# A change to a kernel

A Trainium2 kernel in raw Bass. Each change is traced through the code before it is run; then its result is given, and at the end why.

## The inputs

From the reference program:

~~~python
D_MODEL = 1024
BATCH = 1
SEQ = 256
DEPTH = 1
D_MIX = D_MODEL
ATT_HEADS = 8
HEAD_DIM = 64
D_ATT = ATT_HEADS * HEAD_DIM
CONV_GROUPS = 8
D_CONV = D_MIX - D_ATT
CONV_WIDTH = 31
Q_BLOCK = 128
N_EXPERTS = 32
TOP_K = 4
D_FF = 1024
SWIGLU_LIMIT = 7.0
SWIGLU_ALPHA = 1.702
RMS_EPS = 1e-6
LN_EPS = 1e-5
MASK_VALUE = -1e30
D_IN = 3 * D_ATT + ATT_HEADS + 2 * D_CONV
kernel_name = "hybrid_fox_conformer_moe_layer"
_drawn_inputs = setup_inputs
def setup_inputs(seed: int = 0) -> dict:
    key = jax.random.key(seed)
    ks = jax.random.split(key, 20)
    f32 = jnp.float32
    nrm = lambda k, shape, s: jax.random.normal(k, shape, f32) * s
    return {
        "x": nrm(ks[0], (BATCH, SEQ, D_MODEL), 1.0),
        "norm_mix_g": 1.0 + nrm(ks[1], (D_MODEL,), 0.02),
        "w_in": nrm(ks[2], (D_MODEL, D_IN), D_MODEL ** -0.5),
        "b_f": jax.random.uniform(ks[3], (ATT_HEADS,), f32, 1.0, 5.0),
        "b_glu": nrm(ks[4], (2 * D_CONV,), 0.02),
        "w_dw": nrm(ks[5], (CONV_WIDTH, D_CONV), CONV_WIDTH ** -0.5),
        "b_dw": nrm(ks[6], (D_CONV,), 0.02),
        "ln_g": 1.0 + nrm(ks[7], (D_CONV,), 0.02),
        "ln_b": nrm(ks[8], (D_CONV,), 0.02),
        "w_out": nrm(ks[9], (D_MIX, D_MODEL), D_MIX ** -0.5),
        "norm_ffn_g": 1.0 + nrm(ks[10], (D_MODEL,), 0.02),
        "w_router": nrm(ks[11], (D_MODEL, N_EXPERTS), D_MODEL ** -0.5),
        "b_router": nrm(ks[12], (N_EXPERTS,), 0.01),
        "w_gu": nrm(ks[13], (N_EXPERTS, D_MODEL, 2 * D_FF), D_MODEL ** -0.5),
        "b_gu": nrm(ks[14], (N_EXPERTS, 2 * D_FF), 0.02),
        "w_down": nrm(ks[15], (N_EXPERTS, D_FF, D_MODEL), D_FF ** -0.5),
        "b_down": nrm(ks[16], (N_EXPERTS, D_MODEL), 0.02),
        "norm_final_g": 1.0 + nrm(ks[17], (D_MODEL,), 0.02),
    }
def setup_inputs(seed=0):
    import zlib
    import numpy as np
    out = dict(_drawn_inputs(seed))
    spreads = {}
    factors = {'b_gu': 5.555, 'b_down': 6.379, 'norm_final_g': 2.869}
    for name, (base, spread) in spreads.items():
        noise = np.random.default_rng([zlib.crc32(name.encode()), seed]).standard_normal(out[name].shape)
        drawn = base * np.exp(spread * noise) if base else spread * noise
        out[name] = __import__('jax').numpy.asarray(drawn.astype(out[name].dtype))
    for name, factor in factors.items():
        out[name] = (out[name] * factor).astype(out[name].dtype)
    return out
~~~

## The kernel

This version passes the check below. Parts that the changes do not touch are left out, as marked.

~~~python
from contextlib import ExitStack
import concourse.bass as bass
import numpy as np
from concourse import mybir
F32 = mybir.dt.float32
BF16 = mybir.dt.bfloat16
I32 = mybir.dt.int32
U32 = mybir.dt.uint32
ALU = mybir.AluOpType
ACT = mybir.ActivationFunctionType
AX = mybir.AxisListType
P = 128
# ... lines 13 to 19 left out
SLOTS = 21
SLOT = 2048
CAP = 64
def hybrid_layer(nc, x, norm_mix_g, w_in, b_f, b_glu, w_dw, b_dw, ln_g, ln_b, w_out, norm_ffn_g,
                 w_router, b_router, w_gu, b_gu, w_down, b_down, norm_final_g, out):
    _, SEQ, D = x.shape
# ... lines 26 to 32 left out
    TB = SEQ // P
# ... lines 34 to 41 left out
    PIECES = ["glu_a", "glu_g", "q", "k", "v", "out_conv", "out_att"]
    PIECE_COLS = {"q": 0, "k": D_ATT, "v": 2 * D_ATT,
                  "glu_a": 3 * D_ATT + HEADS, "glu_g": 3 * D_ATT + HEADS + D_CONV}
    F_COL = 3 * D_ATT
    FIRST_PIECE = SLOTS - 1 - 2 * len(PIECES)
    UP_CHUNKS, DOWN_CHUNKS = KB, FB // 2
    CHUNKS = UP_CHUNKS + DOWN_CHUNKS
    assert FIRST_PIECE == 6
    UNROLL = next(u for u in range(1, E + 1) if u * CHUNKS % SLOTS == 0)
    LOOP_FROM = E % UNROLL
    LOOPS = E // UNROLL
    ROUNDS = UNROLL * CHUNKS // SLOTS
    def slot_of(e, i):
        return (CHUNKS * e + i) % SLOTS
    def uses_of(e, i):
        s = slot_of(e, i)
        piece_before = FIRST_PIECE <= s < SLOTS - 1 and (s - FIRST_PIECE) % 2 == 0
        return int(piece_before) + (CHUNKS * e + i) // SLOTS + 1
    GROUPS = [(0, [0, 1, 2, 3]), (0, [4, 5, 6, 7])] + [(1, [h, h + 1]) for h in range(0, HEADS, 2)]
    with ExitStack() as ctx:
        def sb(name, shape, dt):
            return ctx.enter_context(nc.sbuf_tensor(name, shape, dt))
        def sem(name):
            return ctx.enter_context(nc.semaphore(name))
        ring = sb("ring", [P, (SLOTS - 1) * SLOT], F32)
        region_q = sb("region_q", [P, 2048], F32)
# ... lines 68 to 73 left out
        hn = region_q[:, :].rearrange("p (t d) -> p t d", t=TB)
        gate_h, sig_h, up_h = (region_q[:, 512 * n:512 * (n + 1)] for n in range(3))
        result = hn
# ... lines 77 to 83 left out
        act_t_flat, y_sb, scatter_flat = (region_x[:, 512 * n:512 * (n + 1)] for n in (1, 2, 3))
        act_t = act_t_flat.rearrange("p (j n) -> p j n", j=4)
        scatter_sb = scatter_flat.rearrange("p (j n) -> p j n", j=4)
        bdown_sb = region_x[:, 512:1536]
        v_sb = region_m[:, 0:1024].rearrange("p (s n) -> p s n", s=TB)
        u_pad = region_m[:, 1024:1024 + CB * (SEQ + PAD)].rearrange("p (c t) -> p c t", c=CB)
        ln_tmp = region_m[:, 1024:2048].rearrange("p (c t) -> p c t", c=CB)
        conv_y = region_m[:, CONV_Y:CONV_Y + 1024].rearrange("p (c t) -> p c t", c=CB)
        att_y = region_m[:, CONV_Y + 1024:CONV_Y + 2048].rearrange("p (c t) -> p c t", c=CB)
# ... lines 93 to 105 stand in the diff
        ident_b = sb("ident_b", [P, P], BF16)
        causal = sb("causal", [P, P], BF16)
        upto = sb("upto", [P, P], BF16)
        ones_b = sb("ones_b", [P, P], BF16)
        mean_w = sb("mean_w", [P, P], F32)
        count = sb("count", [P, SEQ], F32)
        expert_no = sb("expert_no", [P, E], F32)
        cols = sb("cols", [P, 36], F32)
# ... lines 114 to 119 left out
        stat = sb("stat", [P, 16], F32)
# ... lines 121 to 143 left out
        resid = ctx.enter_context(nc.psum_tensor("resid", [P, TB, D], F32))
# ... lines 145 to 147 left out
        x_in = [sem(f"x_in{t}") for t in range(TB)]
        vecs_in, dw_in, wf_in, bf_in = sem("vecs_in"), sem("dw_in"), sem("wf_in"), sem("bf_in")
        bgu_in, router_in, final_gain_in = sem("bgu_in"), sem("router_in"), sem("final_gain_in")
        x_again_in, bdown_in, decay_in, result_out = sem("x_again_in"), sem("bdown_in"), sem("decay_in"), sem("result_out")
        slot_full = [sem(f"slot_full{s}") for s in range(SLOTS)]
        slots_used = sem("slots_used")
        ident_step, ident_ready, consts_step, consts_ready = sem("ident_step"), sem("ident_ready"), sem("consts_step"), sem("consts_ready")
        count_step, count_ready, aug_zeroed = sem("count_step"), sem("count_ready"), sem("aug_zeroed")
        bias_sel_ready, bgu_cast, bgu_rest, pads_ready, moe_zeroed = sem("bias_sel_ready"), sem("bgu_cast"), sem("bgu_rest"), sem("pads_ready"), sem("moe_zeroed")
        x_squared, x_mean, x_root, x_scale, xn_ready = sem("x_squared"), sem("x_mean"), sem("x_root"), sem("x_scale"), sem("xn_ready")
        vecs_turned, cols_ready, xn_turned, xnt_ready, x_added = sem("vecs_turned"), sem("cols_ready"), sem("xn_turned"), sem("xnt_ready"), sem("x_added")
        proj_done, proj_copied, u_ready = sem("proj_done"), sem("proj_copied"), sem("u_ready")
        tap_done, fg_step, decay_exp, decay_ready = sem("tap_done"), sem("fg_step"), sem("decay_exp"), sem("decay_ready")
        mean_done, centred, squared, var_done, var_ready, root_ready = sem("mean_done"), sem("centred"), sem("squared"), sem("var_done"), sem("var_ready"), sem("root_ready")
        ln_step, normed, swish_sig, conv_ready = sem("ln_step"), sem("normed"), sem("swish_sig"), sem("conv_ready")
        scores_done, max_step, max_ready, exp_done, sum_step, probs_ready = sem("scores_done"), sem("max_step"), sem("max_ready"), sem("exp_done"), sem("sum_step"), sem("probs_ready")
        probs_turned, probs_t_ready, att_done, att_copied = sem("probs_turned"), sem("probs_t_ready"), sem("att_done"), sem("att_copied")
        conv_added, h_done, h_copied, h_squared, h_mean, h_root, h_scale = sem("conv_added"), sem("h_done"), sem("h_copied"), sem("h_squared"), sem("h_mean"), sem("h_root"), sem("h_scale")
        h1_copied, hn_ready, h_turned, ht_ready = sem("h1_copied"), sem("hn_ready"), sem("h_turned"), sem("ht_ready")
        part_act, part_dve, part_pool = sem("part_act"), sem("part_dve"), sem("part_pool")
        logits_done, logits_t_ready, logits_turned = sem("logits_done"), sem("logits_t_ready"), sem("logits_turned")
        top_step, top_diff, top_exp, gates_ready, chosen_ready = sem("top_step"), sem("top_diff"), sem("top_exp"), sem("gates_ready"), sem("chosen_ready")
        places_done, gates_turned, gates_t_ready, place_ready, over_ready = sem("places_done"), sem("gates_turned"), sem("gates_t_ready"), sem("place_ready"), sem("over_ready")
        select_ready, gathered, tok_t_ready = sem("select_ready"), sem("gathered"), sem("tok_t_ready")
        weighted_ready, weighted_turned, scatter_ready = sem("weighted_ready"), sem("weighted_turned"), sem("scatter_ready")
        gate_clamped, up_clamped, sig_ready, glu_ready, act_ready = sem("gate_clamped"), sem("up_clamped"), sem("sig_ready"), sem("glu_ready"), sem("act_ready")
        act_turned, act_t_ready, y_ready, scattered = sem("act_turned"), sem("act_t_ready"), sem("y_ready"), sem("scattered")
        o_squared, o_mean, o_root, o_scale, result_ready = sem("o_squared"), sem("o_mean"), sem("o_root"), sem("o_scale"), sem("result_ready")
        BANK_OF = {n: (n - 1) % 4 for n in range(1, 10)} | {10: 1, 11: 3}
        MEAN_BANK = VAR_BANK = 0
        HT_BANKS = ((1, 2), (0, 1))
        LOGITS_BANK, CHOICE_BANK = 3, 2
        def first_slot(name):
            return FIRST_PIECE + 2 * PIECES.index(name)
        def piece(name):
            s = first_slot(name)
            view = ring[:, s * SLOT:(s + 2) * SLOT]
            return view.rearrange("p (k n) -> p k n", k=4 if name.startswith("out") else KB)
        def chunk(s):
            return ring[:, s * SLOT:(s + 1) * SLOT] if s < SLOTS - 1 else region_k[:, :]
# ... lines 188 to 209 left out
        def _(sp):
            for t in range(TB):
                sp.dma_start(x_sb[:, t, :], x[0, t * P:(t + 1) * P, :]).then_inc(x_in[t], 16)
            at = 0
            for vec, n in ((norm_mix_g, KB), (b_glu, 2 * CB), (b_dw, CB), (ln_g, CB), (ln_b, CB), (norm_ffn_g, KB)):
                sp.dma_start(vec_rows[at:at + n, :], vec.rearrange("(a p) -> a p", p=P)).then_inc(vecs_in, 16)
                at += n
            sp.dma_start(dw_rows, w_dw).then_inc(dw_in, 16)
            for name in PIECES:
# ... lines 219 to 225 left out
                sp.dma_start(piece(name), src).then_inc(slot_full[s], 16)
                if name == "glu_g":
                    src = b_gu.rearrange("(e g) (u h n) -> g u e h n", g=2, u=2, h=2)
                    for part in range(3):
                        for g in range(2):
                            for u in range(2):
                                c = (2 * g + u) * HALF
                                sp.dma_start(bgu_raw[32 * part:32 * part + 32, c:c + HALF], src[g, u]).then_inc(bgu_in, 16)
# ... lines 234 to 240 stand in the diff
                else:
                    j = 2 * (i - UP_CHUNKS)
                    src = w_down[e, j * P:(j + 2) * P, :].rearrange("(b p) n -> p b n", p=P)
                    sp.dma_start(chunk(s).rearrange("p (b n) -> p b n", b=2), src).then_inc(slot_full[s], 16)
            def expert(e, k, turn):
                for i in range(CHUNKS):
# ... lines 247 to 257 stand in the diff
                sp.wait_ge(slots_used, o * CHUNKS + CHUNKS * E)
                for i in range(CHUNKS):
                    load_chunk(e, i, slot_of(E, i))
            extras(sp, extra)
            for t in range(TB):
                sp.wait_ge(result_ready, t + 1)
                sp.dma_start(out[0, t * P:(t + 1) * P, :], result[:, t, :]).then_inc(result_out, 16)
            sp.wait_ge(result_out, 16 * TB)
        @block.gpsimd
        def _(pool):
            nc.gpsimd.memset(ident[:, :], 0.0).then_inc(ident_step, 1)
            pool.wait_ge(ident_step, 1)
            nc.gpsimd.affine_select(out=ident[:, :], in_=ident[:, :], compare_op=ALU.not_equal, fill=1.0,
                                    base=0, pattern=[[-1, P]], channel_multiplier=1).then_inc(ident_ready, 1)
# ... lines 272 to 303 left out
            for n, (rows, casts) in enumerate(((slice(32, 64), 1), (slice(64, 96), 1), (slice(64, 96), 3))):
                pool.wait_ge(bgu_cast, casts)
                nc.gpsimd.tensor_tensor(bgu_raw[rows, :], bgu_raw[rows, :], flat[rows, :], ALU.subtract).then_inc(bgu_rest, 1)
                pool.wait_ge(bgu_rest, n + 1)
            for part in range(3):
                view = bias_sel[:, :, :].rearrange("p e (h c) -> p e h c", h=2)
                nc.gpsimd.affine_select(out=view, in_=view, compare_op=ALU.not_equal, fill=1.0, base=-32 * part,
                                        pattern=[[-2, E // 2], [-1, 2], [0, CAP]], channel_multiplier=1)\
                    .then_inc(bias_sel_ready, 1)
                pool.wait_ge(bias_sel_ready, part + 1)
            pool.wait_ge(att_done, len(GROUPS))
# ... lines 315 to 320 stand in the diff
            less_part(0, 1, 2)
            pool.wait_ge(logits_turned, TB)
            nc.gpsimd.memset(gates_t, 0.0).then_inc(moe_zeroed, 1)
            less_part(1, 1, 4)
        @block.scalar
        def _(act):
            act.dma_start(wf_sb[:, :, :], w_in[:, F_COL:F_COL + HEADS].rearrange("(k p) n -> p k n", p=P)).then_inc(wf_in, 16)
# ... lines 328 to 337 stand in the diff
            act.dma_start(br_row[:, :], b_router.partition_broadcast(P)).then_inc(router_in, 16)
            act.wait_ge(proj_done, 1)
            act.wait_ge(bf_in, 16)
            nc.scalar.activation(fg[:, 0, :], work[0:HEADS, 0, 0:SEQ], ACT.Identity, bias=bf_col[:, :]).then_inc(proj_copied, 1)
            act.wait_ge(fg_step, 1)
            nc.scalar.activation(fg[:, 2, :], fg[:, 1, :], ACT.Exp).then_inc(decay_exp, 1)
            act.wait_ge(fg_step, 2)
            nc.scalar.activation(fg[:, 4, :], fg[:, 3, :], ACT.Ln).then_inc(decay_exp, 1)
# ... lines 346 to 348 left out
            for c in range(CB):
# ... lines 350 to 354 left out
                if c == 1:
                    act.wait_ge(bgu_in, 16 * 12)
                    nc.scalar.activation(flat[0:96, :], bgu_raw[0:96, :], ACT.Copy).then_inc(bgu_cast, 1)
# ... lines 358 to 361 left out
            for rows, rests in ((slice(32, 64), 1), (slice(64, 96), 2)):
                act.wait_ge(bgu_rest, rests)
                nc.scalar.activation(flat[rows, :], bgu_raw[rows, :], ACT.Copy).then_inc(bgu_cast, 1)
            def split_heads(n):
                dst, first = (q_aug if n < 8 else k_aug), 4 * (n % 2)
                act.wait_ge(proj_done, n)
                for odd in range(2):
                    h = first + odd
                    done = nc.scalar.activation(
                        dst[0:DH, h:h + 3:2, :],
                        work[DH * odd:DH * odd + DH, BANK_OF[n], :].rearrange("p (c t) -> p c t", c=2), ACT.Copy)
                done.then_inc(proj_copied, 1)
# ... lines 374 to 383 stand in the diff
            copy_values(10)
            act.wait_ge(centred, 1)
            nc.scalar.activation(ln_tmp, conv_y, ACT.Square).then_inc(squared, 1)
            def exps(g):
                heads = GROUPS[g][1]
                act.wait_ge(max_ready, g + 1)
                if g == 2:
                    act.wait_ge(proj_done, 11)
# ... lines 392 to 394 left out
                for n in range(len(heads)):
                    done = nc.scalar.activation(probs(g)[:, n * w:(n + 1) * w], work[:, S_BANKS[g % 2], n * w:(n + 1) * w],
                                                ACT.Exp, scale=SCALE, bias=amax[:, g, n:n + 1], accum_out=asum[:, g, n:n + 1])
                done.then_inc(exp_done, 1)
            def copy_output(qb):
                act.wait_ge(att_done, 2 if qb == 0 else len(GROUPS))
                nc.scalar.activation(att_y[:, :, qb * P:(qb + 1) * P], work[:, O_BANK, :].rearrange("p (k t) -> p k t", k=4),
                                     ACT.Copy).then_inc(att_copied, 1)
            exps(0)
# ... lines 404 to 415 stand in the diff
            for g in range(4, len(GROUPS)):
                exps(g)
            def square_h(t):
                if t == 0:
                    act.wait_ge(h_copied, 1)
                    act.wait_ge(conv_ready, 1)
                else:
                    act.wait_ge(h1_copied, 2)
                mean_square(hn[:, t, :], region_m[:, 1024:2048] if t == 0 else region_m[:, T1_PARTS:T1_PARTS + 1024],
                            stat[:, 8 + t:9 + t], h_squared)
            def root_h(t):
                act.wait_ge(h_mean, t + 1)
                nc.scalar.activation(stat[:, 12 + t:13 + t], stat[:, 10 + t:11 + t], ACT.Sqrt).then_inc(h_root, 1)
            def copy_h1(half):
                act.wait_ge(h_done, 2 + half)
                nc.scalar.activation(hn[:, 1, half * HALF:(half + 1) * HALF], resid[:, 1, half * HALF:(half + 1) * HALF],
# ... lines 432 to 441 stand in the diff
                    .then_inc(logits_t_ready, 1)
            square_h(0)
            copy_output(1)
            act.wait_ge(moe_zeroed, 1)
            act.dma_start(bdown_sb[0:E, :], b_down).then_inc(bdown_in, 16)
            root_h(0)
            cast_part(0, 0)
            copy_h1(0)
# ... lines 450 to 462 left out
            nc.scalar.activation(gates_t[0:E, :], work[0:E, TURN_BANK, 0:SEQ], ACT.Copy).then_inc(gates_t_ready, 1)
            def expert_pass(n):
                act.wait_ge(gate_clamped, n + 1)
                nc.scalar.activation(sig_h, gate_h, ACT.Sigmoid, scale=SWIGLU_ALPHA).then_inc(sig_ready, 1)
                act.wait_ge(weighted_turned, n + 1)
                nc.scalar.activation(scatter_flat, work[:, TURN_BANK, :], ACT.Copy).then_inc(scatter_ready, 1)
                act.wait_ge(act_turned, n + 1)
                nc.scalar.activation(act_t_flat, work[:, TURN_BANK, :], ACT.Copy).then_inc(act_t_ready, 1)
                act.wait_ge(slots_used, n * CHUNKS + CHUNKS)
                nc.scalar.activation(y_sb, work[:, OUT_BANK, :], ACT.Copy).then_inc(y_ready, 1)
            experts(act, lambda e, k, turn: expert_pass(e))
            total = extras(act, lambda e, r, o: expert_pass(o + E))
            nc.scalar.activation(stat[:, 15:16], stat[:, 14:15], ACT.Sqrt).then_inc(o_root, 1)
            for t in range(TB):
                act.wait_ge(scattered, total * (TB * (SEQ // CAP - 1)) + (TB * (E - 1) + t + 1))
                mean_square(resid[:, t, :], work[:, GATE_BANK:UP_BANK + 1, :].rearrange("p b n -> p (b n)"), stat[:, t:t + 1], o_squared)
                act.wait_ge(o_mean, t + 1)
                nc.scalar.activation(stat[:, 4 + t:5 + t], stat[:, 2 + t:3 + t], ACT.Sqrt).then_inc(o_root, 1)
        @block.vector
        def _(dve):
            V = nc.vector
            def inv_rms(n, src, mid, into, squared_sem, mean_sem, root_sem, scale_sem, roots_before=0):
                dve.wait_ge(squared_sem, n + 1)
                V.tensor_scalar(mid[0], src, 1.0 / D, RMS_EPS, ALU.mult, ALU.add).then_inc(mean_sem, 1)
# ... lines 487 to 489 left out
            for t in range(TB):
                inv_rms(t, stat[:, t:t + 1], (stat[:, 2 + t:3 + t], stat[:, 4 + t:5 + t]), stat[:, 6 + t:7 + t],
                        x_squared, x_mean, x_root, x_scale)
                V.tensor_scalar(xn[:, t, :], x_sb[:, t, :], stat[:, 6 + t:7 + t], None, ALU.mult).then_inc(xn_ready, 1)
# ... lines 494 to 498 left out
            for n in range(4):
                t, g = n // 2, n % 2
                dve.wait_ge(xn_turned, n + 1)
                V.tensor_tensor(xn_t[:, 4 * g:4 * g + 4, t * P:(t + 1) * P], work[:, n, :].rearrange("p (k t) -> p k t", k=4),
                                cols[:, G_MIX + 4 * g:G_MIX + 4 * g + 4].unsqueeze(2).to_broadcast([P, 4, P]),
                                ALU.mult).then_inc(xnt_ready, 1)
            dve.wait_ge(proj_copied, 1)
            V.scalar_tensor_tensor(fg[:, 1, :], fg[:, 0, :], -1.0, fg[:, 0, :], ALU.mult, ALU.min).then_inc(fg_step, 1)
# ... lines 507 to 509 left out
            V.scalar_tensor_tensor(fg[:, 5, :], fg[:, 0, :], 0.0, fg[:, 4, :], ALU.min, ALU.subtract).then_inc(fg_step, 1)
            V.memset(fg[:, 1, :], 1.0).then_inc(fg_step, 1)
            dve.wait_ge(fg_step, 4)
            V.tensor_tensor_scan(fg[:, 4, :], fg[:, 1, :], fg[:, 5, :], 0.0, ALU.mult, ALU.add).then_inc(fg_step, 1)
            dve.wait_ge(fg_step, 5)
            V.tensor_scalar(fg[:, 2, :], fg[:, 4, :], 1.0 / SCALE, None, ALU.mult).then_inc(decay_ready, 1)
            V.tensor_scalar(fg[:, 3, :], fg[:, 4, :], -1.0 / SCALE, None, ALU.mult).then_inc(decay_ready, 1)
            OPS = TAPS + 1
            with dve.Fori(0, CB) as c:
                dve.wait_ge(proj_copied, c + 2)
                V.tensor_tensor(u_pad[:, c, PAD:PAD + SEQ], u_pad[:, c, PAD:PAD + SEQ], conv_y[:, c, :], ALU.mult).then_inc(u_ready, 1)
                dve.wait_ge(u_ready, c + 1)
                for j in range(TAPS):
                    acc = conv_y[:, c, :] if j % 2 == 0 else conv_b
                    src, w = u_pad[:, c, j:j + SEQ], dw_cols[:, c, j:j + 1]
                    if j == 0:
                        done = V.tensor_scalar(acc, src, w, cols[:, bass.ds(c + B_DW, 1)], ALU.mult, ALU.add)
                    elif j == 1:
                        done = V.tensor_scalar(acc, src, w, None, ALU.mult)
                    else:
                        dve.wait_ge(tap_done, c * OPS + (j - 1))
                        done = V.scalar_tensor_tensor(acc, src, w, acc, ALU.mult, ALU.add)
# ... lines 532 to 535 left out
            V.tensor_tensor(conv_y, conv_y, work[:, MEAN_BANK, 0:SEQ].unsqueeze(1).to_broadcast([P, CB, SEQ]), ALU.subtract)\
                .then_inc(centred, 1)
            def row_max(g):
# ... lines 539 to 544 left out
                V.tensor_scalar(amax[:, g, 0:len(heads)], amax[:, g, 0:len(heads)], -SCALE, None, ALU.mult)\
                    .then_inc(max_ready, 1)
            def normalise(g):
# ... lines 548 to 554 left out
                V.tensor_tensor(view, view, asum[:, g, 0:n].unsqueeze(2).to_broadcast([P, n, w]), ALU.mult)\
                    .then_inc(probs_ready, 1)
            def copy_turned(g):
                dve.wait_ge(probs_turned, g + 1)
                if g >= 2:
                    dve.wait_ge(att_done, g - 1)
                V.tensor_copy(probs_t[:, g % 2, :], work[:, T_BANK, :]).then_inc(probs_t_ready, 1)
            row_max(0)
            row_max(1)
            dve.wait_ge(var_done, 1)
            V.tensor_scalar(ln_s[:, 0, :], work[:, VAR_BANK, 0:SEQ], LN_EPS, None, ALU.add).then_inc(var_ready, 1)
            normalise(0)
            normalise(1)
            dve.wait_ge(root_ready, 1)
            V.reciprocal(ln_s[:, 0, :], ln_s[:, 1, :]).then_inc(ln_step, 1)
            dve.wait_ge(ln_step, 1)
            V.tensor_tensor(conv_y, conv_y, ln_s[:, 0, :].unsqueeze(1).to_broadcast([P, CB, SEQ]), ALU.mult)\
# ... lines 572 to 577 stand in the diff
                                cols[:, LN_B + c:LN_B + c + 1], ALU.mult, ALU.add).then_inc(ln_step, 1)
            dve.wait_ge(ln_step, 1 + CB)
            V.tensor_tensor(conv_y, conv_y, ln_tmp, ALU.mult).then_inc(conv_ready, 1)
            for g in range(3, len(GROUPS) + 2):
                if g < len(GROUPS):
# ... lines 583 to 589 stand in the diff
                ins.then_inc(top_step, 1)
                dve.wait_ge(top_step, steps[0])
            dve.wait_ge(count_ready, 3)
            then(V.tensor_scalar(expert_no[:, :], count[:, 0:E], -1.0, None, ALU.add))
            dve.wait_ge(router_in, 32)
            def copy_h_turned(t, g):
                dve.wait_ge(h_turned, 2 * t + g + 1)
                V.tensor_tensor(h_t[:, 4 * g:4 * g + 4, t * P:(t + 1) * P], work[:, HT_BANKS[t][g], :].rearrange("p (k t) -> p k t", k=4),
                                cols[:, G_FFN + 4 * g:G_FFN + 4 * g + 4].unsqueeze(2).to_broadcast([P, 4, P]),
                                ALU.mult).then_inc(ht_ready, 1)
            def scale_h(t):
                inv_rms(t, stat[:, 8 + t:9 + t], (stat[:, 10 + t:11 + t], stat[:, 12 + t:13 + t]), stat[:, 14 + t:15 + t],
                        h_squared, h_mean, h_root, h_scale)
                V.tensor_scalar(hn[:, t, :], hn[:, t, :], stat[:, 14 + t:15 + t], None, ALU.mult).then_inc(hn_ready, 1)
            def choose(t):
                dve.wait_ge(logits_turned, t + 1)
                then(V.scalar_tensor_tensor(logits[:, t, :], work[:, CHOICE_BANK, t * E:(t + 1) * E], stat[:, 14 + t:15 + t], br_row[:, :],
                                            ALU.mult, ALU.add))
                then(V.max(out=top8[:, t, :], in_=logits[:, t, :]))
                then(V.max_index(out=top8_i[:, t, :], in_max=top8[:, t, :], in_values=logits[:, t, :]))
                then(V.tensor_copy(top_i[:, t, :], top8_i[:, t, 0:TOP_K]))
                then(V.tensor_tensor(onehot[:, 0, t, :, :], expert_no[:, :].unsqueeze(1).to_broadcast([P, TOP_K, E]),
                                     top_i[:, t, :].unsqueeze(2).to_broadcast([P, TOP_K, E]), ALU.is_equal))
                then(V.tensor_reduce(chosen[:, t, :], onehot[:, 0, t, :, :].rearrange("p k e -> p e k"), AX.X, ALU.add))
                V.tensor_copy(chosen_b[:, t, :], chosen[:, t, :]).then_inc(chosen_ready, 1)
            dve.wait_ge(h_done, 1)
            V.tensor_copy(hn[:, 0, :], resid[:, 0, :]).then_inc(h_copied, 1)
            copy_h_turned(0, 0)
            copy_h_turned(0, 1)
            scale_h(0)
            copy_h_turned(1, 0)
            choose(0)
            copy_h_turned(1, 1)
            scale_h(1)
            dve.wait_ge(part_act, 3)
            V.tensor_tensor(hn[:, 1, :], hn[:, 1, :], hn_parts[1][:, 0, :], ALU.subtract).then_inc(part_dve, 1)
            choose(1)
            dve.wait_ge(places_done, 1)
            V.tensor_tensor(place[:, :, 0:E], work[:, TURN_BANK, 0:TB * E].rearrange("p (t e) -> p t e", t=TB), chosen[:, :, :],
                            ALU.mult).then_inc(place_ready, 1)
            dve.wait_ge(place_ready, 1)
            def select_tokens(e, r, g):
                dve.wait_ge(gathered, g)
                for t in range(TB):
                    done = V.tensor_scalar(select[:, t, :], count[:, bass.ds(r * CAP, CAP)], place[:, t, bass.ds(e, 1)], None,
                                           ALU.is_equal)
                done.then_inc(select_ready, 1)
            def weigh_tokens(e, r, g):
                dve.wait_ge(gathered, g + 1)
                for t in range(TB):
                    done = V.tensor_scalar(weighted[:, t, CAP:2 * CAP], count[:, bass.ds(r * CAP, CAP)],
                                           place[:, t, bass.ds(e, 1)], gates[:, t, bass.ds(e, 1)], ALU.is_equal, ALU.mult)
                done.then_inc(weighted_ready, 1)
            def expert_pass(n):
# ... lines 644 to 648 left out
                V.tensor_tensor(sig_h, sig_h, gate_h, ALU.mult).then_inc(glu_ready, 1)
                dve.wait_ge(glu_ready, n + 1)
                dve.wait_ge(up_clamped, n + 1)
                V.scalar_tensor_tensor(up_h, up_h, 1.0, sig_h, ALU.add, ALU.mult).then_inc(act_ready, 1)
            def copy_tokens(g):
                dve.wait_ge(gathered, g + 1)
                V.tensor_tensor(tok_t, work[:, OUT_BANK, :].rearrange("p (k c) -> p k c", k=KB),
                                cols[:, G_FFN:G_FFN + KB].unsqueeze(2).to_broadcast([P, KB, CAP]), ALU.mult).then_inc(tok_t_ready, 1)
            select_tokens(0, 0, 0)
            V.tensor_tensor(top_w[:, 0, :, :], top8[:, :, 0:TOP_K], top8[:, :, 0:1].to_broadcast([P, TB, TOP_K]),
                            ALU.subtract).then_inc(top_diff, 1)
# ... lines 660 to 663 left out
            then(V.tensor_tensor(top_w[:, 2, :, :], top_w[:, 1, :, :], top_s[:, 1, :].unsqueeze(2).to_broadcast([P, TB, TOP_K]),
                                 ALU.mult))
            for t in range(TB):
                then(V.tensor_tensor(onehot[:, 1, t, :, :], onehot[:, 0, t, :, :],
                                     top_w[:, 2, t, :].unsqueeze(2).to_broadcast([P, TOP_K, E]), ALU.mult))
# ... lines 669 to 673 left out
            then(V.tensor_tensor_scan(over_f[:, 1, :], over_f[:, 3, :], over_f[:, 0, :], 0.0, ALU.mult, ALU.add))
            then(V.tensor_tensor(over_f[:, 2, :], over_f[:, 1, :], over_f[:, 0, :], ALU.subtract))
# ... lines 676 to 691 left out
            for t in range(TB):
                inv_rms(t, stat[:, t:t + 1], (stat[:, 2 + t:3 + t], stat[:, 4 + t:5 + t]), stat[:, 6 + t:7 + t],
                        o_squared, o_mean, o_root, o_scale, roots_before=1)
                V.scalar_tensor_tensor(result[:, t, :], resid[:, t, :], stat[:, 6 + t:7 + t], final_gain,
                                       ALU.mult, ALU.mult).then_inc(result_ready, 1)
        @block.tensor
        def _(pe):
            def mm(out_, lhsT, rhs, start, stop):
                return nc.tensor.matmul(out_, lhsT, rhs, start=start, stop=stop, skip_group_check=True)
            pe.wait_ge(ident_ready, 1)
            pe.wait_ge(vecs_in, 16 * 6)
            nc.tensor.transpose(work[:, 3, 0:36], vec_rows, ident[0:36, 0:36])
            pe.wait_ge(dw_in, 16)
            for c in range(CB):
                last = nc.tensor.transpose(work[:, 3, 64 + 32 * c:64 + 32 * c + TAPS], dw_rows[:, c * P:(c + 1) * P],
                                           ident[0:TAPS, 0:TAPS])
            last.then_inc(vecs_turned, 1)
            for n in range(4):
# ... lines 710 to 713 left out
                for j in range(4):
                    last = nc.tensor.transpose(work[:, n, j * P:(j + 1) * P], xn[:, t, (4 * g + j) * P:(4 * g + j + 1) * P], ident[:, :])
                last.then_inc(xn_turned, 1)
            def arrived(name):
                pe.wait_ge(slot_full[first_slot(name)], 16)
            def columns(bank, at, name, c):
                for kb in range(KB):
                    last = mm(work[:, bank, at:at + SEQ], piece(name)[:, kb, c * P:(c + 1) * P], xn_t[:, kb, :], kb == 0, kb == KB - 1)
                return last
            pe.wait_ge(xnt_ready, 4)
            pe.wait_ge(wf_in, 16)
            for kb in range(KB):
# ... lines 726 to 736 stand in the diff
                name = "q" if n < 8 else "k"
                if n % 2 == 0:
                    arrived(name)
                pe.wait_ge(proj_copied, n - 4)
                columns(BANK_OF[n], 0, name, 2 * (n % 2))
                last = columns(BANK_OF[n], SEQ, name, 2 * (n % 2) + 1)
                last.then_inc(proj_done, 1)
            def values(n):
# ... lines 745 to 747 left out
            arrived("v")
# ... lines 749 to 751 left out
            for t in range(TB):
                for h in range(2):
                    last = mm(resid[:, t, h * HALF:(h + 1) * HALF], ident[:, :], x_again[:, t, h * HALF:(h + 1) * HALF], True, False)
            last.then_inc(x_added, 1)
# ... lines 756 to 771 left out
            def turn(g):
# ... lines 773 to 777 left out
                for b in range(4):
                    last = nc.tensor.transpose(work[:, T_BANK, b * P:(b + 1) * P], probs(g)[:, b * P:(b + 1) * P], ident[:, :])
# ... lines 780 to 792 left out
            def project(name, t, h):
                for kb in range(4):
                    last = mm(resid[:, t, h * HALF:(h + 1) * HALF],
# ... lines 796 to 817 left out
            arrived("out_conv")
            arrived("out_att")
# ... lines 820 to 844 left out
            def turn_h(t, g):
# ... lines 846 to 848 left out
                else:
                    pe.wait_ge(h1_copied, g + 1)
                    if g > 0:
                        pe.wait_ge(ht_ready, 1)
                for j in range(4):
                    last = nc.tensor.transpose(work[:, HT_BANKS[t][g], j * P:(j + 1) * P], hn[:, t, (4 * g + j) * P:(4 * g + j + 1) * P],
                                               ident[:, :])
                last.then_inc(h_turned, 1)
# ... lines 857 to 861 left out
            def turn_logits(t):
# ... lines 863 to 865 left out
                nc.tensor.transpose(work[:, CHOICE_BANK, t * E:(t + 1) * E], logits_t[:, t * P:(t + 1) * P], ident[0:E, 0:E])\
# ... lines 867 to 873 left out
            pe.wait_ge(ht_ready, 2)
            pe.wait_ge(probs_t_ready, len(GROUPS))
            route(0, range(KB)).then_inc(logits_done, 1)
# ... lines 877 to 879 left out
            pe.wait_ge(ht_ready, 3)
            route(1, range(0, KB // 2))
            turn_h(1, 1)
            pe.wait_ge(ht_ready, 4)
            route(1, range(KB // 2, KB)).then_inc(logits_done, 1)
# ... lines 885 to 892 left out
            def gather(g):
                pe.wait_ge(select_ready, g + 1)
                for kb in range(KB):
                    for n in range(3 * TB):
                        last = mm(work[:, OUT_BANK, kb * CAP:(kb + 1) * CAP], hn_parts[n // 3][:, n % 3, kb * P:(kb + 1) * P],
                                  select[:, n // 3, :], n == 0, n == 3 * TB - 1)
                last.then_inc(gathered, 1)
            def turn_gates():
                pe.wait_ge(gates_ready, 1)
                pe.wait_ge(over_ready, 1)
                for t in range(TB):
                    last = nc.tensor.transpose(work[0:E, TURN_BANK, t * P:(t + 1) * P], gates[:, t, :], ident[:, :])
                last.then_inc(gates_turned, 1)
            def add_bdown():
                pe.wait_ge(bdown_in, 16)
                for t in range(TB):
                    for h in range(2):
                        mm(resid[:, t, h * HALF:(h + 1) * HALF], gates_t[:, t * P:(t + 1) * P], bdown_sb[:, h * HALF:(h + 1) * HALF], False, False)
# ... lines 911 to 919 stand in the diff
                    arrived_chunk(kb)
                    w = chunk(slot(kb))
                    for bank in (GATE_BANK, UP_BANK):
                        for h in range(2):
                            c = bank * D_FF + h * HALF
                            last = mm(work[CAP * h:CAP * (h + 1), bank, :], tok_t[:, kb, :], w[:, c:c + HALF], False, kb == KB - 1)
                    last.then_inc(slots_used, 1)
                if is_first:
                    pe.wait_ge(gates_t_ready, 1)
                pe.wait_ge(weighted_ready, n + 1)
                for h in range(2):
                    for t in range(TB):
                        last = nc.tensor.transpose(work[:, TURN_BANK, (h * TB + t) * P:(h * TB + t + 1) * P],
                                                   weighted[:, t, (1 - h) * CAP:(1 - h) * CAP + P], ident[:, :])
# ... lines 934 to 940 left out
                for j in range(4):
                    last = nc.tensor.transpose(work[:, TURN_BANK, j * P:(j + 1) * P], up_h[:, j * P:(j + 1) * P], ident[:, :])
                last.then_inc(act_turned, 1)
                pe.wait_ge(act_t_ready, n + 1)
                if next_g is not None:
                    pe.wait_ge(tok_t_ready, next_g + 1)
# ... lines 947 to 950 left out
                        f = 2 * m + b
                        lhsT = act_t[:, f % 4, (f // 4) * CAP:(f // 4 + 1) * CAP]
                        for h in range(2):
                            last = mm(work[CAP * h:CAP * (h + 1), OUT_BANK, :], lhsT, w[:, b * D + h * HALF:b * D + (h + 1) * HALF],
                                      f == 0, f == FB - 1)
                    last.then_inc(slots_used, 1)
                pe.wait_ge(y_ready, n + 1)
                for t in range(TB):
                    for h in range(2):
                        last = mm(resid[:, t, h * HALF:(h + 1) * HALF], scatter_sb[:, h * TB + t, :], y_sb, False, False)
                    last.then_inc(scattered, 1)
            pe.wait_ge(part_pool, 3)
            gather(0)
            pe.wait_ge(bias_sel_ready, 3)
            pe.wait_ge(bgu_cast, 4)
            experts(pe, lambda e, k, turn: expert_pass(e, e, e, e + 1, lambda i: slot_arrived(k, i, turn), lambda i: slot_of(k, i),
                                                       is_first=(k == 0 and LOOP_FROM > 0)))
            def extra(e, r, o):
                gather(o + (E + 1))
                expert_pass(e, o + E, o + (E + 1), None,
                            lambda i: pe.wait_ge(slot_full[slot_of(E, i)], o * 16 + 16 * uses_of(E, i)), lambda i: slot_of(E, i))
            extras(pe, extra)
_INS = ["x", "norm_mix_g", "w_in", "b_f", "b_glu", "w_dw", "b_dw", "ln_g", "ln_b", "w_out", "norm_ffn_g",
# ... lines 974 to 986 left out
~~~

## The check

Each version is built for the chip and then run in the instruction-level simulator with its race detector on. The run must end, and the outputs must be finite and agree with the reference within bounds. A version can fail by a data race, a semaphore race, a deadlock, NaN or inf, wrong values, a read of memory that it has not written, or a refusal by the build. The simulator fills memory that was never written with NaN and refuses most reads of bytes that still belong to an earlier tile.

## Change 1, to the kernel above

~~~diff
--- before.py
+++ after.py
@@ -93,13 +93,14 @@
         early_probs = region_m[:, CONV_Y + 1024:CONV_Y + 2048].rearrange("p (b n) -> p b n", b=2)
         hn_parts = [region_m[:, at:at + 1536].bitcast(BF16).rearrange("p (s d) -> p s d", s=3) for at in (0, T1_PARTS)]
         final_gain = region_m[:, CONV_Y + 1024:CONV_Y + 2048]
-        ROWS_SLOT, DECAY_SLOT, X_SLOT = 3, 4, 5
+        ROWS_SLOT, DECAY_SLOT, BGU_SLOT = 3, 4, 5
         vec_rows = ring[0:36, ROWS_SLOT * SLOT:ROWS_SLOT * SLOT + P]
         dw_rows = ring[0:TAPS, ROWS_SLOT * SLOT + P:ROWS_SLOT * SLOT + P + D_CONV]
         fg = ring[0:HEADS, DECAY_SLOT * SLOT:DECAY_SLOT * SLOT + 6 * SEQ].rearrange("p (n t) -> p n t", n=6)
         count_i = ring[:, DECAY_SLOT * SLOT + 6 * SEQ:DECAY_SLOT * SLOT + 7 * SEQ].bitcast(I32)
-        bgu_raw = ring[:, X_SLOT * SLOT:(X_SLOT + 1) * SLOT]
-        x_again = bgu_raw.rearrange("p (t d) -> p t d", t=TB)
+        bgu_raw = ring[:, BGU_SLOT * SLOT:(BGU_SLOT + 1) * SLOT]
+        X_SLOT = FIRST_PIECE + 2 * PIECES.index("q")
+        x_again = ring[:, X_SLOT * SLOT:(X_SLOT + 1) * SLOT].rearrange("p (t d) -> p t d", t=TB)
         bgu_parts = sb("bgu_parts", [96, 2, 1024], BF16)
         bias_sel = sb("bias_sel", [96, E // 2, P], BF16)
         ident = sb("ident", [P, P], F32)
@@ -234,7 +235,7 @@
             released = {"glu_a": (proj_done, 5), "glu_g": (proj_done, 5), "q": (proj_done, 7), "k": (proj_done, 9),
                         "v": (proj_done, 11), "out_conv": (conv_added, 1), "out_att": (h_done, 3)}
             last_use = {ROWS_SLOT: ((vecs_turned, 1),), DECAY_SLOT: ((decay_in, 32), (count_ready, 1)),
-                        X_SLOT: ((x_added, 1),), SLOTS - 1: ((logits_done, TB),)}
+                        BGU_SLOT: ((bgu_cast, 4),), X_SLOT: ((x_added, 1),), SLOTS - 1: ((logits_done, TB),)}
             def load_chunk(e, i, s):
                 if i < UP_CHUNKS:
                     sp.dma_start(chunk(s), w_gu[e, i * P:(i + 1) * P, :]).then_inc(slot_full[s], 16)
@@ -247,11 +248,11 @@
                     number = CHUNKS * k + i
                     if number >= SLOTS:
                         sp.wait_ge(slots_used, turn * (UNROLL * CHUNKS) + number - SLOTS + 1)
-                    elif FIRST_PIECE <= number < SLOTS - 1:
+                    elif number in last_use:
+                        for used in last_use[number]:
+                            sp.wait_ge(*used)
+                    elif number >= FIRST_PIECE:
                         sp.wait_ge(*released[PIECES[(number - FIRST_PIECE) // 2]])
-                    else:
-                        for used in last_use.get(number, ()):
-                            sp.wait_ge(*used)
                     load_chunk(e, i, slot_of(k, i))
             experts(sp, expert, peel=UNROLL)
             def extra(e, r, o):
@@ -315,6 +316,8 @@
             nc.gpsimd.memset(bdown_sb, 0.0).then_inc(moe_zeroed, 1)
             def less_part(t, n, casts):
                 pool.wait_ge(part_act, casts)
+                if t == 0:
+                    pool.wait_ge(hn_ready, 1)
                 nc.gpsimd.tensor_tensor(hn[:, t, :] if n == 0 else hn_parts[t][:, 2, :], hn[:, t, :], hn_parts[t][:, n, :],
                                         ALU.subtract).then_inc(part_pool, 1)
             less_part(0, 0, 1)
@@ -328,10 +331,11 @@
             act.dma_start(bf_col[:, :], b_f.rearrange("(a b) -> a b", b=1)).then_inc(bf_in, 16)
             def mean_square(src, junk, into, done):
                 nc.scalar.activation(junk, src, ACT.Square, accum_out=into).then_inc(done, 1)
+            act.wait_ge(ident_ready, 1)
+            nc.scalar.activation(stat[:, 15:16], ident[:, 0:1], ACT.Sqrt)
             for t in range(TB):
                 act.wait_ge(x_in[t], 16)
                 mean_square(x_sb[:, t, :], xn[:, t, :], stat[:, t:t + 1], x_squared)
-            for t in range(TB):
                 act.wait_ge(x_mean, t + 1)
                 nc.scalar.activation(stat[:, 4 + t:5 + t], stat[:, 2 + t:3 + t], ACT.Sqrt).then_inc(x_root, 1)
             act.dma_start(wr_sb[:, :, :], w_router.rearrange("(k p) n -> p k n", p=P)).then_inc(router_in, 16)
@@ -374,10 +378,10 @@
             split_heads(6)
             act.wait_ge(bgu_rest, 3)
             nc.scalar.activation(flat[64:96, :], bgu_raw[64:96, :], ACT.Copy).then_inc(bgu_cast, 1)
-            act.wait_ge(bgu_cast, 4)
+            split_heads(7)
             act.dma_start(x_again, x[0, :, :].rearrange("(t p) d -> p t d", p=P)).then_inc(x_again_in, 16)
-            for n in range(7, 10):
-                split_heads(n)
+            split_heads(8)
+            split_heads(9)
             def copy_values(n):
                 act.wait_ge(proj_done, n)
                 nc.scalar.activation(v_sb[:, n - 10, :], work[:, BANK_OF[n], :], ACT.Copy).then_inc(proj_copied, 1)
@@ -404,12 +408,12 @@
             exps(1)
             act.wait_ge(var_ready, 1)
             nc.scalar.activation(ln_s[:, 1, :], ln_s[:, 0, :], ACT.Sqrt).then_inc(root_ready, 1)
+            copy_values(11)
             act.wait_ge(normed, 1)
             for c in range(CB):
                 done = nc.scalar.activation(ln_tmp[:, c, :], conv_y[:, c, :], ACT.Sigmoid,
                                             scale=cols[:, LN_G + c:LN_G + c + 1], bias=cols[:, LN_B + c:LN_B + c + 1])
             done.then_inc(swish_sig, 1)
-            copy_values(11)
             exps(2)
             exps(3)
             copy_output(0)
@@ -432,10 +436,11 @@
                                      ACT.Copy).then_inc(h1_copied, 1)
             def cast_part(t, n):
                 if n == 0:
-                    act.wait_ge(hn_ready, t + 1)
+                    act.wait_ge(h_scale, t + 1)
+                    nc.scalar.activation(hn_parts[t][:, 0, :], resid[:, t, :], ACT.Copy, scale=stat[:, 14 + t:15 + t]).then_inc(part_act, 1)
                 else:
                     act.wait_ge(part_pool if t == 0 else part_dve, 1)
-                nc.scalar.activation(hn_parts[t][:, n, :], hn[:, t, :], ACT.Copy).then_inc(part_act, 1)
+                    nc.scalar.activation(hn_parts[t][:, 1, :], hn[:, t, :], ACT.Copy).then_inc(part_act, 1)
             def copy_logits(t):
                 act.wait_ge(logits_done, t + 1)
                 nc.scalar.activation(logits_t[:, t * P:(t + 1) * P], work[0:E, 3, t * P:(t + 1) * P], ACT.Copy)\
@@ -572,6 +577,7 @@
                 .then_inc(normed, 1)
             row_max(2)
             copy_turned(0)
+            copy_turned(1)
             dve.wait_ge(swish_sig, 1)
             for c in range(CB):
                 V.tensor_scalar(conv_y[:, c, :], conv_y[:, c, :], cols[:, LN_G + c:LN_G + c + 1],
@@ -583,7 +589,8 @@
                     row_max(g)
                 if g <= len(GROUPS):
                     normalise(g - 1)
-                copy_turned(g - 2)
+                if g > 3:
+                    copy_turned(g - 2)
             steps = [0]
             def then(ins):
                 steps[0] += 1
@@ -726,11 +733,12 @@
                 last = mm(work[0:HEADS, 0, 0:SEQ], wf_sb[:, kb, :], xn_t[:, kb, :], kb == 0, kb == KB - 1)
             last.then_inc(proj_done, 1)
             arrived("glu_a")
-            arrived("glu_g")
             for c in range(CB):
                 if c == 3:
                     pe.wait_ge(proj_copied, 1)
                 columns(BANK_OF[2 + c], 0, "glu_a", c)
+                if c == 0:
+                    arrived("glu_g")
                 last = columns(BANK_OF[2 + c], SEQ, "glu_g", c)
                 last.then_inc(proj_done, 1)
             for n in range(6, 10):
@@ -911,9 +919,9 @@
             def slot_arrived(k, i, turn):
                 pe.wait_ge(slot_full[slot_of(k, i)], turn * (16 * ROUNDS) + 16 * uses_of(k, i))
             def expert_pass(e, n, g, next_g, arrived_chunk, slot, is_first=False):
-                pe.wait_ge(tok_t_ready, g + 1)
                 for bank in (GATE_BANK, UP_BANK):
                     mm(work[:, bank, :], bias_sel[:, e // 2, :], bgu_parts[:, e % 2, bank * 512:(bank + 1) * 512], True, False)
+                pe.wait_ge(tok_t_ready, g + 1)
                 for kb in range(KB):
                     if is_first and kb == KB // 2:
                         turn_gates()
~~~

### Trace

1. Hunks, in order:
- `X_SLOT` becomes `BGU_SLOT` (still 5), and `x_again` moves to ring slot 6+2*2=10, the first slot of piece "q".
- SP `last_use` gains `BGU_SLOT: bgu_cast 4`. `X_SLOT` (10) keeps `x_added 1`.
- The SP branch order changes, so `last_use` is tested first.
- Pool `less_part` adds `hn_ready 1` for t == 0.
- ACT gets a warm-up Sqrt into `stat[:,15:16]`, and its two norm loops are merged.
- The `x_again` DMA moves behind `split_heads(7)`, without the `bgu_cast` wait.
- `copy_values(11)` moves ahead of `normed`.
- `cast_part(t, 0)` reads `resid` scaled by `stat[14+t]` after `h_scale`, instead of `hn` after `hn_ready`.
- DVE `copy_turned(1)` moves ahead of `swish_sig`.
- PE `arrived("glu_g")` and `tok_t_ready` each move later.

2. Is slot 10 free when `x_again` lands? PE projections n=6 and n=7 read "q", and `proj_done` 7 is posted by n=7. `split_heads(7)` makes ACT wait `proj_done` 7 before it issues the DMA. PE has then finished with slots 10 and 11. The size is TB*D = 2*1024 = 2048 elements, exactly one slot. The piece load itself landed before PE used it (`arrived(name)`). Closed.

3. SP chunk waits by number:
- 0, 1, 2: no wait, as before.
- 3: `vecs_turned`. 4: `decay_in` and `count_ready`.
- 5: `bgu_cast` 4. The four increments are the full copy, the two row copies and the last `flat[64:96]` copy. That last copy waits `bgu_rest` 3, so Pool's in-place subtractions are finished too.
- 6 to 9: `proj_done` 5. 10: `x_added`. 11: (11-6)//2 = 2, "q", `proj_done` 7.
- 20: `logits_done` TB. 21 onward: `slots_used`.

`x_added` is posted by the last of the four matmuls that read `x_again`. `uses_of` still counts one piece load on slot 10, and `x_again_in` is a separate semaphore. Closed.

4. Can the early ACT work lock up? DVE `inv_rms(0)` needs only `x_squared` 1 and `x_root` 1. ACT now gives square 0, waits `x_mean` 1, gives root 0, then does t=1. The chain advances. The warm-up reads `ident` after `ident_ready`, and the values 0 and 1 are legal for Sqrt. `stat[:,15]` is next written by DVE at `scale_h(1)`, long after ACT increments that DVE has waited on. Closed.

5. `copy_values(11)` now waits `proj_done` 11 before `normed`. The PE lines around `values(11)` and `turn(1)` are left out, so their placement cannot be followed. From the printed DVE side, `normalise(0)` and `normalise(1)` precede the wait on `root_ready`, and ACT posts `root_ready` before the moved copy. `copy_turned(1)` uses `probs_t[:,1]` and needs `probs_turned` 2, and `normalise(1)` has already run. Nothing printed closes a cycle.

6. PE: glu_a column 0 does not read the glu_g piece, and `arrived("glu_g")` precedes its first use. The expert bias matmuls write banks 0 and 1 before `tok_t_ready`. For n=0, PE has passed `ht_ready` 4, so the DVE readers of those turned banks are finished. For n>0, PE's transposes of `up_h` follow the activation that consumed the clamped gate and up values. `tok_t` is still waited on before the k loop. Closed.

7. `cast_part(0, 0)`: ACT waits `h_scale` 1, then reads `resid[:,0,:]`. DVE's own copy of `resid[:,0]` posted `h_copied`, which precedes `h_squared` and therefore `h_scale`, so there is no ACT/DVE clash on those banks. PE's next writes there are `add_bdown` and scatter, after the gates and hence after ACT's casts. `[P,1]` scale pointers on ACTIVATE are described by the Trainium skill's ScalarE page. The value is the same product, rounded to bf16.

8. What did the removed `hn_ready` wait carry? Through `part_act` it told each consumer that the scaled `hn[:,t]` had been written. For t=0 the consumer is Pool, and the new `pool.wait_ge(hn_ready, 1)` restores the order.

9. For t=1 the consumer is DVE. `scale_h(1)` ends with `V.tensor_scalar(hn[:, 1, :], hn[:, 1, :], stat[:, 15:16], ...)`, posting `hn_ready` 2. The next lines are `dve.wait_ge(part_act, 3)` and `V.tensor_tensor(hn[:, 1, :], hn[:, 1, :], hn_parts[1][:, 0, :], ALU.subtract)`. Does `part_act` 3 imply `hn_ready` 2? The casts are (0,0), (0,1), (1,0), (1,1), and the third increment needs (1,0). Before the change, (1,0) waited `hn_ready` 2, so the answer was yes. Now (1,0) waits `h_scale` 2, posted by the reciprocal ahead of the scaling. (0,1) waits only `part_pool` 1, which carries `hn_ready` 1. Nothing carries `hn_ready` 2.

10. Does queue order on DVE suffice? The Trainium skill's VectorE page says that the drain between operations does not make a same-engine read-after-write safe without a semaphore or an intervening operation. There is no intervening DVE operation here. The kernel treats the case the same way elsewhere: it waits `glu_ready` and `place_ready` on DVE after DVE's own writes, and counts `then(...)` steps. In practice ACT's 1024-element cast may outlast the scaling, but timing is not an order. The write and read of `hn[:, 1, :]`, and the two writes of it, have no semaphore path between them.

11. Other readers of `hn[:,1]` after the scaling: `cast_part(1,1)` waits `part_dve` 1, after the subtraction, and Pool's `less_part(1,1,4)` follows `part_act` 4. Only the DVE pair is exposed.

12. Forecast: the slot moves, branch order, PE reordering and PSUM reads close. The ACT and DVE moves in attention rest partly on left-out lines but show no cycle. The certain defect is the lost order between DVE's scaling of `hn[:, 1, :]` and its own subtraction, independent of schedule. The race detector should report it as a data race.

Verdict before the run: it fails with a data race (chance of passing: 9 in 100).

### Result

The version failed with a data race.

~~~text
RaceCondition: Single-core race (core 0)
READ(region_q) without proper synchronization with prior op WRITE(region_q) which is DVE instruction #209, but this READ is only synchronized with DVE instructions through #208.
Prior Instruction I-2300 : DVE TensorScalarPtr wait:S[h_scale]>=2 out=[dt.float32@region_q_set+1024:[[2048, 128], [1, 1024]]] in=[dt.float32@region_q_set+1024:[[2048, 128], [1, 1024]], dt.float32@stat_set+15:[[16, 128], [1, 1]]] op0=AluOpType.mult reverse0=False op1=AluOpType.bypass reverse1=False apply_transpose=False is_tensor_scalar_addr=False is_scalar_tensor_tensor=False is_tensor_tensor_scan=False negate_second_output=False  update:S[hn_ready]++1
Current Instruction I-2302 : DVE TensorTensor wait:S[part_act]>=3 out=[dt.float32@region_q_set+1024:[[2048, 128], [1, 1024]]] in=[dt.float32@region_q_set+1024:[[2048, 128], [1, 1024]], dt.bfloat16@region_m_set+3072:[[8448, 128], [1, 1024]]] op=AluOpType.subtract  update:S[part_dve]++1
~~~

## Why change 1 failed

Another version passed the same check. Against the failing version (the hunks that bear on the fault; 3 others are left out):

~~~diff
--- before.py
+++ after.py
@@ -439,7 +435,7 @@
                     act.wait_ge(h_scale, t + 1)
                     nc.scalar.activation(hn_parts[t][:, 0, :], resid[:, t, :], ACT.Copy, scale=stat[:, 14 + t:15 + t]).then_inc(part_act, 1)
                 else:
-                    act.wait_ge(part_pool if t == 0 else part_dve, 1)
+                    act.wait_ge(part_dve, t + 1)
                     nc.scalar.activation(hn_parts[t][:, 1, :], hn[:, t, :], ACT.Copy).then_inc(part_act, 1)
             def copy_logits(t):
                 act.wait_ge(logits_done, t + 1)
@@ -607,7 +603,10 @@
             def scale_h(t):
                 inv_rms(t, stat[:, 8 + t:9 + t], (stat[:, 10 + t:11 + t], stat[:, 12 + t:13 + t]), stat[:, 14 + t:15 + t],
                         h_squared, h_mean, h_root, h_scale)
-                V.tensor_scalar(hn[:, t, :], hn[:, t, :], stat[:, 14 + t:15 + t], None, ALU.mult).then_inc(hn_ready, 1)
+            def less_first_part(t):
+                dve.wait_ge(part_act, 2 * t + 1)
+                V.scalar_tensor_tensor(hn[:, t, :], resid[:, t, :], stat[:, 14 + t:15 + t], hn_parts[t][:, 0, :],
+                                       ALU.mult, ALU.subtract).then_inc(part_dve, 1)
             def choose(t):
                 dve.wait_ge(logits_turned, t + 1)
                 then(V.scalar_tensor_tensor(logits[:, t, :], work[:, CHOICE_BANK, t * E:(t + 1) * E], stat[:, 14 + t:15 + t], br_row[:, :],
@@ -624,12 +623,12 @@
             copy_h_turned(0, 0)
             copy_h_turned(0, 1)
             scale_h(0)
+            less_first_part(0)
             copy_h_turned(1, 0)
             choose(0)
             copy_h_turned(1, 1)
             scale_h(1)
-            dve.wait_ge(part_act, 3)
-            V.tensor_tensor(hn[:, 1, :], hn[:, 1, :], hn_parts[1][:, 0, :], ALU.subtract).then_inc(part_dve, 1)
+            less_first_part(1)
             choose(1)
             dve.wait_ge(places_done, 1)
             V.tensor_tensor(place[:, :, 0:E], work[:, TURN_BANK, 0:TB * E].rearrange("p (t e) -> p t e", t=TB), chosen[:, :, :],
~~~

In `scale_h(1)`, DVE writes `hn[:, 1, :]` in I-2300, which waits `h_scale` 2 and posts `hn_ready`. I-2302 then reads and overwrites the same 1024 columns after only `part_act` 3. In the earlier passing kernel the third `part_act`, from `cast_part(1, 0)`, came after `act.wait_ge(hn_ready, t + 1)`, so it carried the scaling's completion back to DVE. The change made that cast wait `h_scale` and read `resid`. Pool's new `hn_ready` 1 covers only t=0, so DVE is known finished only through #208, while the scaling is #209.

The deciding rule, in the message and the Trainium skill's VectorE page, is that DVE queue order alone does not cover a read after a write.

The repair deletes the scaling. `less_first_part` computes `resid*scale - part 0` in one `scalar_tensor_tensor`, after `part_act` `2 * t + 1`. That wait also carries `h_scale`, since ACT waited on it. This cures the fault: the intermediate value no longer exists. ACT's wait in `cast_part(t, 1)` becomes `part_dve` `t + 1` to match; any Pool or PE change is in hunks that are left out.

On a chip the order is not guaranteed, and the skill page measured stale tails for such pairs. Here the ACT cast between them, about 1130 ns by the ScalarE page's formula at 1024 elements, probably lets the write land first. Not run.

The trace in hindsight. The forecast was right. Steps 8 to 10 decided it: they followed the lost `hn_ready` 2 through `part_act` 3 to the exact pair in the message. The claim in step 9 that `h_scale` is "posted by the reciprocal" rests on left-out lines of `inv_rms`; the message confirms only that the scaling waits `h_scale` 2. Step 5 admits left-out PE lines, and step 6's clamp reasoning also leans on unprinted lines. The hunks shown of the passing version do not touch the moves of steps 2 to 7. Its pass supports those steps, but 3 of its hunks are left out, so it does not settle every doubt.

To carry over. When a consumer's input is moved to an earlier source and its wait changed, list every later instruction that relied on its increment to carry the old wait. Include the producer's own engine, since DVE queue order does not cover its next read.
